# A change to a kernel

A Trainium2 kernel in raw Bass. Each change is traced through the code before it is run; then its result is given, and at the end why.

## The inputs

From the reference program:

~~~python
D_MODEL = 2048
BATCH = 1
SEQ = 256
DEPTH = 2
N_A_LAYERS = DEPTH // 2
N_B_LAYERS = DEPTH - N_A_LAYERS
SSM_EXPAND = 2
D_INNER = SSM_EXPAND * D_MODEL
SSM_HEADDIM = 64
N_SSM_HEADS = D_INNER // SSM_HEADDIM
N_SSM_GROUPS = 8
HEADS_PER_GROUP = N_SSM_HEADS // N_SSM_GROUPS
D_STATE = 128
CONV_W = 4
SSD_CHUNK = 128
GN = N_SSM_GROUPS * D_STATE
CONV_DIM = D_INNER + 2 * GN
D_IN_PROJ = D_INNER + CONV_DIM + N_SSM_HEADS
HEAD_DIM = 64
N_Q_HEADS = D_MODEL // HEAD_DIM
N_KV_HEADS = 8
Q_PER_KV = N_Q_HEADS // N_KV_HEADS
WINDOW = 128
KV_WIDTH = N_KV_HEADS * HEAD_DIM
ROPE_THETA = 10000.0
ATTN_SCALE = 1.0 / math.sqrt(HEAD_DIM)
D_FF = 4 * D_MODEL
DEEPNORM_ALPHA = (2.0 * DEPTH) ** 0.25
DEEPNORM_BETA = (8.0 * DEPTH) ** -0.25
LN_EPS = 1e-5
RMS_EPS = 1e-5
kernel_name = 'yoco_ssd_swa_sink_hybrid'
_drawn_inputs = setup_inputs
def setup_inputs(seed: int = 0) -> dict:
    key = jax.random.key(seed)
    ks = jax.random.split(key, 20)
    f32 = jnp.float32
    nrm = lambda k, shape, scale: jax.random.normal(k, shape, f32) * scale
    x = jax.random.normal(ks[0], (BATCH, SEQ, D_MODEL), f32)
    a_w_in = nrm(ks[1], (N_A_LAYERS, D_MODEL, D_IN_PROJ), D_MODEL ** -0.5)
    a_conv_w = nrm(ks[2], (N_A_LAYERS, CONV_W, CONV_DIM), CONV_W ** -0.5)
    a_conv_b = nrm(ks[3], (N_A_LAYERS, CONV_DIM), 0.02)
    dt0 = jnp.exp(jax.random.uniform(ks[4], (N_A_LAYERS, N_SSM_HEADS), f32,
                                     math.log(1e-3), math.log(1e-1)))
    a_dt_bias = dt0 + jnp.log(-jnp.expm1(-dt0))
    a_A_log = jnp.log(jax.random.uniform(ks[5], (N_A_LAYERS, N_SSM_HEADS), f32, 1.0, 16.0))
    a_D = 1.0 + nrm(ks[6], (N_A_LAYERS, N_SSM_HEADS), 0.1)
    a_norm_w = 1.0 + nrm(ks[7], (N_A_LAYERS, D_INNER), 0.02)
    a_w_out = nrm(ks[8], (N_A_LAYERS, D_INNER, D_MODEL), DEEPNORM_BETA * D_INNER ** -0.5)
    kv_w = jnp.concatenate([
        nrm(ks[9], (D_MODEL, KV_WIDTH), D_MODEL ** -0.5),
        nrm(ks[10], (D_MODEL, KV_WIDTH), DEEPNORM_BETA * D_MODEL ** -0.5)], axis=1)
    b_w_q = nrm(ks[11], (N_B_LAYERS, D_MODEL, N_Q_HEADS * HEAD_DIM), D_MODEL ** -0.5)
    b_sinks = nrm(ks[12], (N_B_LAYERS, N_Q_HEADS), 0.5)
    b_w_o = nrm(ks[13], (N_B_LAYERS, N_Q_HEADS * HEAD_DIM, D_MODEL),
                DEEPNORM_BETA * (N_Q_HEADS * HEAD_DIM) ** -0.5)
    mlp_w1 = nrm(ks[14], (DEPTH, D_MODEL, D_FF), DEEPNORM_BETA * D_MODEL ** -0.5)
    mlp_w2 = nrm(ks[15], (DEPTH, D_FF, D_MODEL), DEEPNORM_BETA * D_FF ** -0.5)
    ln_g = 1.0 + nrm(ks[16], (DEPTH, 2, D_MODEL), 0.02)
    ln_b = nrm(ks[17], (DEPTH, 2, D_MODEL), 0.02)
    return {'x': x, 'a_w_in': a_w_in, 'a_conv_w': a_conv_w, 'a_conv_b': a_conv_b,
            'a_dt_bias': a_dt_bias, 'a_A_log': a_A_log, 'a_D': a_D, 'a_norm_w': a_norm_w,
            'a_w_out': a_w_out, 'kv_w': kv_w, 'b_w_q': b_w_q, 'b_sinks': b_sinks,
            'b_w_o': b_w_o, 'mlp_w1': mlp_w1, 'mlp_w2': mlp_w2, 'ln_g': ln_g, 'ln_b': ln_b}
def setup_inputs(seed=0):
    import zlib
    import numpy as np
    out = dict(_drawn_inputs(seed))
    spreads = {}
    factors = {'a_conv_b': 6.149, 'a_norm_w': 23.728, 'b_sinks': 29.712}
    for name, (base, spread) in spreads.items():
        noise = np.random.default_rng([zlib.crc32(name.encode()), seed]).standard_normal(out[name].shape)
        drawn = base * np.exp(spread * noise) if base else spread * noise
        out[name] = __import__('jax').numpy.asarray(drawn.astype(out[name].dtype))
    for name, factor in factors.items():
        out[name] = (out[name] * factor).astype(out[name].dtype)
    return out
~~~

## The kernel

This version passes the check below. Parts that the changes do not touch are left out, as marked.

~~~python
from collections import defaultdict
from contextlib import contextmanager
import numpy as np
import concourse.bass as bass
from concourse import mybir
F32 = mybir.dt.float32
F32R = mybir.dt.float32r
ACT = mybir.ActivationFunctionType
ALU = mybir.AluOpType
AX = mybir.AxisListType
P = 128
T = 256
NH = T // P
D = 2048
KT = D // P
DI = 4096
NG = 8
GH = 8
HD = 64
GW = GH * HD
DS = 128
NHD = NG * GH
# ... lines 23 to 26 left out
BLK = 512
# ... lines 28 to 31 left out
COL_Z, COL_XS, COL_B, COL_C, COL_DT = 0, DI, 2 * DI, 2 * DI + NG * DS, 2 * DI + 2 * NG * DS
CH = 1024
RAW = 4
RING = 8
# ... lines 36 to 39 left out
K_ID, K_TRI, K_STRI, K_AMASK, K_COS, K_SIN, K_END = 0, 128, 256, 384, 640, 704, 768
# ... lines 41 to 53 left out
    def step(self, sem):
        return 16 if sem in self.by_dma else 1
    def up(self, sem):
        self.n[sem] += 1
        return self.step(sem)
    def now(self, sem, back=0):
        return (self.base[sem] + (self.n[sem] - back)) * self.step(sem)
    def next(self, sem, k=1):
        self.n[sem] += k
        return self.now(sem)
# ... lines 64 to 79 left out
def build(nc, t, out):
    w_hi_done = nc.alloc_semaphore("w_hi_done")
    w_split = nc.alloc_semaphore("w_split")
    w_used = nc.alloc_semaphore("w_used")
    first_hi_done = nc.alloc_semaphore("first_hi_done")
    first_split = nc.alloc_semaphore("first_split")
    zeros_ready = nc.alloc_semaphore("zeros_ready")
    act_hi_done = nc.alloc_semaphore("act_hi_done")
    act_split = nc.alloc_semaphore("act_split")
# ... lines 89 to 128 left out
    full = [nc.alloc_semaphore(f"full{b}") for b in range(8)]
    free = [nc.alloc_semaphore(f"free{b}") for b in range(8)]
    output_ready = nc.alloc_semaphore("output_ready")
    loaded = [nc.alloc_semaphore(f"loaded{s}") for s in range(RAW)]
    ident_in = nc.alloc_semaphore("ident_in")
    consts_in = nc.alloc_semaphore("consts_in")
    vectors_in = nc.alloc_semaphore("vectors_in")
    x_in = [nc.alloc_semaphore(f"x_in{g}") for g in range(4)]
# ... lines 137 to 145 left out
    def place(name, shape, dt=F32, offset=None):
        size = int(np.prod(shape[1:])) * 4
        if offset is None:
            offset = at[0]
            at[0] += (size + 31) // 32 * 32
        return nc.alloc_sbuf_tensor_at(name, shape, dt, offset=offset)
    raw = place("raw", [P, RAW, CH])
    whi = place("whi", [P, RING, CH], F32R)
    wlo = place("wlo", [P, RING, CH], F32R)
    actA = place("actA", [P, KT, 2, T], F32R)
# ... lines 156 to 158 left out
    res_at = at[0]
    res = place("res", [P, NH, D])
    ident = place("ident", [P, P])
# ... lines 162 to 164 left out
    csg = place("csg", [P, 2, NH, GH])
    csb_at = at[0]
    csb = place("csb", [P, GH, T])
    vec = place("vec", [P, V_END])
    cw, nw = vec[:, V_CONV:V_CONV + NG * 30], vec[:, V_NORM:V_NORM + DI // P]
    lng, lnb = [vec[:, v:v + 4 * KT].rearrange("p (a t) -> p a t", a=4) for v in (V_LNG, V_LNB)]
    sink = vec[:, V_SINK:V_SINK + 32]
    dtb, alg, Dsk = [vec[:, V_HEAD + i * NHD:V_HEAD + (i + 1) * NHD] for i in range(3)]
    cwg = place("cwg", [P, 2, 30])
    dt = place("dt", [P, NH, NHD])
    te = place("te", [P, NHD])
    ecs = place("ecs", [P, NHD])
    cosb = place("cosb", [P, NH, 32])
    sinb = place("sinb", [P, NH, 32])
    small = place("small", [P, 112])
    scr = (at[0] + 31) // 32 * 32
    space = nc.sbuf_usable_end - scr
    def region(start, limit):
        pos = [start]
        def put(name, shape, dtype=F32):
            x = place(name, shape, dtype, pos[0])
            pos[0] += (int(np.prod(shape[1:])) * 4 + 31) // 32 * 32
            assert pos[0] <= limit, (name, pos[0] - limit)
            return x
        return put
    end = nc.sbuf_usable_end
    put = region(res_at, res_at + NH * D * 4)
# ... lines 192 to 198 stand in the diff
    xh = put("xh", [P, 2, T])
    thb = put("thb", [P, 2, T])
    yb = put("yb", [P, NH, GW])
    zs = put("zs", [P, NH, GW])
# ... lines 203 to 205 left out
    put = region(y_at, y_at + KT * 2 * T * 4)
    kst = put("kst", [P, K_END])
    eA = put("eA", [P, NHD])
    dv = put("dv", [P, 12, NH * NHD])
    dth = place("dth", [P, 2, T], F32, y_at + 16 * 1024)
    cst = place("cst", [P, T], F32, y_at + 24 * 1024)
    assert y_at + 16 * 1024 > y_at + 4 * (K_END + NHD + 12 * P)
    act1 = place("act1", [P, KT, 2, T], F32R, scr)
    hf_early = place("hf_early", [P, 2, BLK], F32, y_at + 28 * 1024)
    gb = place("gb", [P, 2, D], F32, scr)
    put = region(scr + 2 * D * 4, end)
# ... lines 217 to 219 left out
    hf = put("hf", [P, 2, BLK])
    ftok = put("ftok", [P, NH, BLK])
    put = region(scr + 2 * D * 4, end)
    ropeA = put("ropeA", [P, BLK])
    ropeB = put("ropeB", [P, BLK])
    qtok = put("qtok", [P, NH, BLK])
    kz = put("kz", [P, KV, T])
    vtok = place("vtok", [P, NH, BLK], F32, csb_at)
    put = region(scr, scr + 2 * D * 4)
# ... lines 229 to 231 left out
    ps = nc.alloc_psum_tensor("ps", [P, 8, BLK], F32)
# ... lines 233 to 236 left out
    mx, mm_, nm, sb_, es, rs, den, rinv = [small[:, 64 + 4 * i:68 + 4 * i] for i in range(8)]
    def column_chunk(w, r, c, n=BLK):
        rows = CH // n * P
        return w[bass.ds(r, rows), bass.ds(c, n)].rearrange("(k p) n -> p k n", p=P)
# ... lines 241 to 247 stand in the diff
        for r in range(8):
            yield t["w_in"], r * 2 * P, COL_Z + g * GW, BLK
    def slab_chunks(w, row):
        for nb in range(4):
            for r in range(8):
                yield w, row + r * 2 * P, nb * BLK, BLK
    def mlp_chunks(layer, s, first=False):
        if first:
            for r in range(8):
                yield t["w1"][layer], r * 2 * P, s * D, BLK
        for i in range(4 if first else 0, 16):
            for r in range(2):
                yield t["w1"][layer], r * CH, s * D + i * P, P
        yield from slab_chunks(t["w2"][layer], s * D)
    block = nc.Block()
    with block:
        @block.sync
        def _(e):
            C = Counts(e, by_dma)
            n = [0]
            def load(w, r, c, cols, also_next=False, wait=True):
# ... lines 269 to 271 left out
                s = n[0] % RAW
                e.dma_start(
                    raw[:, s, :].rearrange("p (k n) -> p k n", n=cols), column_chunk(w, r, c, cols)).then_inc(
                        loaded[s], C.up(loaded[s]))
                n[0] += 1
            def load_group(g):
# ... lines 278 to 298 stand in the diff
            load_first_group()
            before = dict(C.n)
            load_group(1)
            with C.loop(3, before, 2) as i:
                for b in range(2):
                    load_group(2 * i + 2 + b)
            for half in range(2):
                for args in slab_chunks(t["w_out"], half * D):
                    load(*args)
            def mlp(layer):
                for args in mlp_chunks(layer, 0, first=True):
# ... lines 310 to 314 left out
            for w, blocks in ((t["kv_w"], 2), (t["w_q"], 2)):
                for nb in range(blocks):
                    for r in range(8):
                        load(w, r * 2 * P, nb * BLK, BLK)
            rest = [("o", nb, c) for nb, c in OUT_AFTER_UNITS] + [("o", nb, c) for nb in (2, 3) for c in range(8)]
            for kind, nb, r in FILLS[2:] + rest:
                load(t["w_q"] if kind == "q" else t["w_o"], r * 2 * P, nb * BLK, BLK)
            mlp(1)
            for h, cols in OUTPUT_PIECES:
                e.wait_ge(output_ready, C.next(output_ready))
                e.dma_start(out[0, h * P:(h + 1) * P, cols], res[:, h, cols]).then_inc(out_done, C.up(out_done))
            e.wait_ge(out_done, C.now(out_done))
        @block.tensor
        def _(e):
# ... lines 329 to 332 left out
            def fill(b, counted=True):
                emptied(b)
                C.n[free[b]] += counted
            def chunk():
# ... lines 337 to 357 stand in the diff
                            inside[kt]()
                        e.matmul(ps[:, b, :], whi[:, s, k * P:(k + 1) * P],
                                 act[:, kt, :, :].rearrange("p a n -> p (a n)"), start=(kt == 0), stop=False)
                    slots.append(s)
                    for half in (range(2) if lo_last and h else () if lo_last else (h,)):
                        for k in range(8):
                            kt = 8 * half + k
                            last = e.matmul(ps[:, b, T:2 * T], wlo[:, slots[half], k * P:(k + 1) * P], act[:, kt, 0, :],
                                            start=False, stop=(kt == KT - 1))
                        last.then_inc(w_used, C.up(w_used))
            def column_chunk_products(b0, act, c, ready=0, inside={}, second_half=None):
                if ready:
                    e.wait_ge(act_split, C.next(act_split, ready))
                s = chunk()
                order = [(k, h) for h in range(NH) for k in range(2)] if second_half else [
                    (k, h) for k in range(2) for h in range(NH)]
                for i, (k, h) in enumerate(order):
                    if i in inside:
                        inside[i]()
                    if i == 2 and second_half:
                        second_half()
                    kt = 2 * c + k
                    w = slice(k * BLK, (k + 1) * BLK)
                    tk = slice(h * P, (h + 1) * P)
                    e.matmul(ps[:, b0 + h, :], act[:, kt, 0, tk], whi[:, s, w], start=(kt == 0), stop=False)
                    e.matmul(ps[:, b0 + h, :], act[:, kt, 0, tk], wlo[:, s, w], start=False, stop=False)
                    last = e.matmul(ps[:, b0 + h, :], act[:, kt, 1, tk], whi[:, s, w], start=False, stop=(kt == KT - 1))
                last.then_inc(w_used, C.up(w_used))
            def column_block(b0, act, ready=None, after=None):
                if (ready or {}).get(0, 0) == 4:
                    e.wait_ge(act_split, C.next(act_split, 4))
                    ready = {4: 4}
# ... lines 390 to 395 left out
            def column_block_by_halves(b0, act, ready=((), ()), after=((), ())):
                slots = []
                for h in range(NH):
                    fill(b0 + h)
                    tk = slice(h * P, (h + 1) * P)
                    for c in range(8):
                        if c in ready[h]:
                            e.wait_ge(act_split, C.next(act_split, ready[h][c]))
                        if h == 0:
                            slots.append(chunk())
                        for k in range(2):
                            kt = 2 * c + k
                            w = slice(k * BLK, (k + 1) * BLK)
                            hi_w, lo_w = whi[:, slots[c], w], wlo[:, slots[c], w]
                            e.matmul(ps[:, b0 + h, :], act[:, kt, 0, tk], hi_w, start=(kt == 0), stop=False)
                            e.matmul(ps[:, b0 + h, :], act[:, kt, 0, tk], lo_w, start=False, stop=False)
                            last = e.matmul(ps[:, b0 + h, :], act[:, kt, 1, tk], hi_w, start=False, stop=(kt == KT - 1))
                        if h:
                            last.then_inc(w_used, C.up(w_used))
                        elif c == 7:
                            last.then_inc(half_done, C.up(half_done))
                        if c in after[h]:
                            after[h][c]()
            def slab(act, ready=None, after=None, by_halves=None):
                for nb in range(3 if by_halves else 4):
                    column_block(2 * (nb % 2), act, ready if nb == 0 else None, after if nb == 0 else None)
                if by_halves:
                    column_block_by_halves(2, act, after=((), by_halves))
            def transposes(b, tiles, counted=True):
                fill(b, counted)
# ... lines 426 to 447 stand in the diff
                e.wait_ge(consts_in, C.next(consts_in))
                fill(4)
                for c in range(NH):
                    last = e.matmul(ps[:, 4, c * NHD:(c + 1) * NHD], kst[:, K_TRI:K_TRI + P],
                                    dv[:, 11, c * NHD:(c + 1) * NHD], start=True, stop=True)
                last.then_inc(full[4], C.up(full[4]))
                fill(5)
                e.matmul(ps[:, 5, 0:NHD], kst[:, K_STRI:K_STRI + P], dv[:, 11, 0:NHD],
                                       start=True, stop=True).then_inc(full[5], C.up(full[5]))
            def cs_transposes():
                e.wait_ge(cs_ready, C.next(cs_ready))
                fill(6)
                for c in range(NH):
                    last = e.transpose(ps[0:NHD, 6, c * P:(c + 1) * P], cs[:, c, :], ident[:, :])
                last.then_inc(full[6], C.up(full[6]))
            def s1(par):
# ... lines 464 to 466 left out
                fill(6)
# ... lines 468 to 470 left out
            def intra(c, b):
                e.wait_ge(m_ready, C.next(m_ready))
                fill(b)
                for h in range(GH):
                    for a in range(2):
                        last = e.matmul(ps[a * HD:(a + 1) * HD, b, h * HD:(h + 1) * HD],
                                        em[:, c, h * P + a * HD:h * P + (a + 1) * HD],
                                        xdt[:, c, h * HD:(h + 1) * HD], start=True, stop=True)
                last.then_inc(full[b], C.up(full[b]))
            def s4():
                e.wait_ge(xdt_ready, C.next(xdt_ready))
                fill(4)
# ... lines 483 to 485 left out
                s4()
                intra(1, 7)
            def s67():
                for c in range(NH):
# ... lines 490 to 499 stand in the diff
                column_block(2, actA, after={0: [dt_transposes], 4: [dt_sums], 6: [cs_transposes]})
            def group(par, prev):
                pieces = {0: lambda: s1(prev), 3: s4_both}
                for i in range(6):
                    row_tile(i % 2, actA)
# ... lines 505 to 508 left out
                column_block(2, actA, after={5: [s67]})
# ... lines 510 to 515 left out
            def norm_transposes(h, g):
                e.wait_ge(normed[h], C.next(normed[h]))
                transposes(4 + g, [res[:, h, (4 * g + i) * P:(4 * g + i + 1) * P] for i in range(4)],
                           counted=False)
# ... lines 520 to 522 left out
            slab(actA, ready={0: 1, 2: 1, 4: 1, 6: 1},
                 after={3: [s4], 5: [lambda: intra(1, 7)], 7: [s67]})
            slab(act1, ready={0: 1, 2: 1, 4: 1, 6: 1}, by_halves=during(0))
# ... lines 526 to 558 left out
            def scores(b, c, j):
# ... lines 560 to 563 left out
                for i in range(4):
                    rows, bank, k = slice((i % 2) * HD, (i % 2 + 1) * HD), 4 + i % 2, (i // 2) * w
                    last = e.matmul(ps[:, bank, k:k + w], qT[rows, 2 * j + i // 2, c * P:(c + 1) * P], kz[rows, kv, 0:w],
                                    start=True, stop=True)
                    if i >= 2:
                        last.then_inc(full[bank], C.up(full[bank]))
            def p_transposes(c):
# ... lines 571 to 575 left out
                for k in range(4 * (1 + c)):
                    head, at = (k // 2, k % 2 * P) if c else (k, 0)
                    for a in range(2):
                        tk = slice(a * HD, (a + 1) * HD)
                        last = e.transpose(ps[:, 6 + a, k * HD:(k + 1) * HD], pb[tk, head, at:at + P], ident[tk, tk])
                        if k == 4 * (1 + c) - 1:
                            last.then_inc(full[6 + a], C.up(full[6 + a]))
            def values(b, c, j):
# ... lines 584 to 586 left out
                for t in range(2):
                    for kc in range(1 + c):
                        for a in range(2):
                            last = e.matmul(ps[a * HD:(a + 1) * HD, 6, t * P:(t + 1) * P],
                                            vtok[:, kc, kv * HD:(kv + 1) * HD],
                                            pT[:, (1 + c) * (2 * t + a) + kc, :], start=(kc == 0), stop=(kc == c))
                last.then_inc(full[6], C.up(full[6]))
# ... lines 594 to 606 left out
            def attention():
                fills = iter(FILLS)
                def filler(inside={}):
                    kind, nb, c = next(fills)
# ... lines 611 to 648 left out
        def _(e):
            C = Counts(e, by_dma)
            C.n[w_used] = -1
            def split_weights():
                i = C.n[w_hi_done]
                if i < TOTAL:
                    s, r = i % RING, i % RAW
                    e.wait_ge(loaded[r], C.next(loaded[r]))
                    e.activation(whi[:, s, :], raw[:, r, :], ACT.Copy).then_inc(w_hi_done, C.up(w_hi_done))
            def step():
                C.n[w_used] += 1
                if C.n[w_hi_done] < TOTAL and C.any(w_used, back=RING - 1 - LEAD):
                    e.wait_ge(w_used, C.now(w_used, back=RING - 1 - LEAD))
                split_weights()
            def products():
                e.wait_ge(w_used, C.now(w_used))
            def hi(dst, src):
                e.activation(dst, src, ACT.Copy).then_inc(act_hi_done, C.up(act_hi_done))
# ... lines 667 to 686 stand in the diff
                e.activation(amask[:, :, :].rearrange("p a n -> p (a n)"), kst[:, K_AMASK:K_AMASK + 2 * P], ACT.Copy)
                e.wait_ge(vectors_in, C.next(vectors_in))
                e.activation(eA[:, :], alg[:, :], ACT.Exp)
            def dt_cross(used):
                e.wait_ge(w_used, used)
                e.activation(dth[:, 0, :], ps[:, 4, T:2 * T], ACT.Copy).then_inc(cross_out, C.up(cross_out))
# ... lines 693 to 696 left out
            def dt_decays():
# ... lines 698 to 700 left out
                e.activation(te[:, :], ps[:, 5, 0:NHD], ACT.Exp).then_inc(free[5], C.up(free[5]))
            def dt_cs2():
                e.wait_ge(full[6], C.next(full[6]))
                e.activation(cst[0:NHD, :], ps[0:NHD, 6, 0:T], ACT.Copy).then_inc(free[6], C.up(free[6]))
                e.wait_ge(free[6], C.now(free[6]))
                e.activation(var, ident[:, 0:2], ACT.Copy, scale=0.0).then_inc(cs_turned, C.up(cs_turned))
            def cross(i, used=None):
                if used is None:
                    products()
                else:
                    e.wait_ge(w_used, used)
                e.activation(xpad[:, i % 2, 3:3 + T], ps[:, i % 2, T:2 * T], ACT.Copy).then_inc(
                    cross_out, C.up(cross_out))
# ... lines 714 to 717 left out
            def tanh(i):
                e.wait_ge(conv_done, C.next(conv_done))
                e.activation(thb[:, i % 2, :], xh[:, i % 2, :], ACT.Tanh).then_inc(tanh_done, C.up(tanh_done))
# ... lines 721 to 728 left out
            def decay(c, par):
# ... lines 730 to 732 left out
                for h in range(GH):
                    last = e.activation(em[:, c, h * P:(h + 1) * P], csb[:, h, c * P:(c + 1) * P], ACT.Relu,
                                        bias=csg[:, par, c, h:h + 1], scale=-1.0)
                last.then_inc(clamped, C.up(clamped))
# ... lines 737 to 745 left out
            def scale_y():
                e.wait_ge(rstd_ready, C.next(rstd_ready))
                for c in range(NH):
                    e.activation(xdt[:, c, :], yb[:, c, :], ACT.Copy, scale=rstd[:, c:c + 1]).then_inc(
# ... lines 750 to 784 stand in the diff
                for _ in range(4):
                    step()
                C.n[full[4]] += 1
                dt_decays()
# ... lines 789 to 793 left out
            def hi_y(half, g):
                act = act1 if half else actA
                hi(act[:, 4 * g:4 * g + 4, 0, :], yT[:, 16 * half + 4 * g:16 * half + 4 * g + 4, :])
            def group(par, last=False):
# ... lines 798 to 801 left out
                cross(0)
                step()
                decay(0, par)
                tanh(0)
                a1()
                step()
                cross(1)
# ... lines 809 to 843 left out
            group(0, last=True)
# ... lines 845 to 860 left out
            step()
            step()
            e.wait_ge(yT_done, C.next(yT_done))
            for g in range(4):
# ... lines 865 to 871 stand in the diff
                e.wait_ge(act_split, C.now(act_split))
                for i in range(4):
                    kt = 4 * g + i
                    last = e.activation(buf[:, g % 2, i * P:(i + 1) * P], ps[:, bank, i * P:(i + 1) * P], ACT.Identity,
                                        bias=lnb[:, l, kt:kt + 1], scale=lng[:, l, kt:kt + 1])
                last.then_inc(act_affine, C.up(act_affine))
                e.wait_ge(act_affine, C.now(act_affine))
                normed_hi(h, g, buf)
            def normed_hi(h, g, buf):
                hi(actA[:, 4 * g:4 * g + 4, 0, h * P:(h + 1) * P],
# ... lines 882 to 886 left out
            def norm(l, buf):
# ... lines 888 to 894 left out
                C.n[act_split] += 1
# ... lines 896 to 944 left out
            def kz_out(h):
                e.wait_ge(full[6 + h], C.next(full[6 + h]))
                for j in range(2):
                    rows = slice(j * HD, (j + 1) * HD)
                    last = e.activation(kz[rows, :, h * P:(h + 1) * P].rearrange("p (t j) n -> p t j n", j=2)[:, :, j, :],
                                        tiles(6 + h)[rows, :, :], ACT.Copy)
                last.then_inc(free[6 + h], C.up(free[6 + h]))
                if h:
                    e.wait_ge(free[7], C.now(free[7]))
                    e.activation(var, ident[:, 0:2], ACT.Copy, scale=0.0).then_inc(keys_out, C.up(keys_out))
            def qT_out(h):
                e.wait_ge(full[7 - h], C.next(full[7 - h]))
                e.activation(qT[:, :, h * P:(h + 1) * P], tiles(7 - h), ACT.Copy).then_inc(
# ... lines 958 to 970 left out
            def scale_p(c):
                e.wait_ge(sums_ready, C.next(sums_ready))
                w = T if c else P
                for i in range(4):
                    last = e.activation(pb[:, i, 0:w], pb[:, i, 0:w], ACT.Copy, scale=rinv[:, i:i + 1])
                last.then_inc(p_scaled, C.up(p_scaled))
# ... lines 977 to 983 left out
            def o_hi(b, c, j):
                kt = 2 * (2 * b + j)
# ... lines 986 to 1027 left out
        def _(e):
            C = Counts(e, by_dma)
            C.n[w_used] = -1
            def split_weights():
                i = C.n[w_split]
                if i < TOTAL:
                    s, r = i % RING, i % RAW
                    e.wait_ge(w_hi_done, C.next(w_hi_done))
                    e.tensor_tensor(wlo[:, s, :], raw[:, r, :], whi[:, s, :].bitcast(F32), ALU.subtract).then_inc(
                        w_split, C.up(w_split))
            def step():
                C.n[w_used] += 1
                split_weights()
            def products():
                e.wait_ge(w_used, C.now(w_used))
            def lo(dst, src, hi_part, done=act_split):
                e.wait_ge(act_hi_done, C.next(act_hi_done))
                e.tensor_tensor(dst, src, hi_part.bitcast(F32), ALU.subtract).then_inc(done, C.up(done))
            def tiles(b):
                return ps[:, b, :].rearrange("p (t n) -> p t n", n=P)
            def heads(x, n=GH):
                return x.rearrange("p (h d) -> p h d", h=n)
# ... lines 1050 to 1060 stand in the diff
                for cols, hi_done, split in ((slice(0, BLK), first_hi_done, first_split), (slice(BLK, CH), w_hi_done, w_split)):
                    e.wait_ge(hi_done, C.next(hi_done))
                    e.tensor_tensor(wlo[:, 0, cols], raw[:, 0, cols], whi[:, 0, cols].bitcast(F32), ALU.subtract).then_inc(
# ... lines 1064 to 1073 stand in the diff
                e.wait_ge(dve_step, C.now(dve_step))
            def rotations_out():
                e.wait_ge(consts_in, C.next(consts_in))
                e.tensor_copy(cosb[:, :, :].rearrange("p c n -> p (c n)"), kst[:, K_COS:K_COS + 64])
# ... lines 1078 to 1084 left out
            def softplus():
                e.wait_ge(full[5], C.next(full[5]))
                e.tensor_tensor(v.rearrange("p (c h) -> p c h", c=NH),
                                ps[:, 5, 0:2 * P].rearrange("p (c n) -> p c n", c=NH)[:, :, NHD:2 * NHD],
                                dtb[:, :].unsqueeze(1).broadcast_to([P, NH, NHD]), ALU.add).then_inc(
# ... lines 1090 to 1113 left out
                e.scalar_tensor_tensor(
                    dv[:, 11, :].rearrange("p (c h) -> p c h", c=NH), dt[:, :, :], -1.0,
                    eA[:, :].unsqueeze(1).broadcast_to([P, NH, NHD]), ALU.mult, ALU.mult).then_inc(dt_ready, C.up(dt_ready))
            def dt_sums():
                e.wait_ge(full[4], C.next(full[4]))
                e.tensor_copy(cs[:, :, :].rearrange("p c h -> p (c h)"), ps[:, 4, 0:2 * NHD]).then_inc(
# ... lines 1120 to 1126 left out
            def conv_sum(i):
                x = i % 2
                e.wait_ge(cross_out, C.next(cross_out))
                e.tensor_tensor(xpad[:, x, 3:3 + T], ps[:, x, 0:T], xpad[:, x, 3:3 + T], ALU.add).then_inc(
                    free[x], C.up(free[x]))
            def conv(i, par, summed=False):
                x = i % 2
                w = [cwg[:, par, i * 5 + k:i * 5 + k + 1] for k in range(5)]
                if not summed:
                    conv_sum(i)
                e.wait_ge(free[x], C.now(free[x]))
                e.tensor_scalar(xh[:, x, :], xpad[:, x, 3:3 + T], w[3], w[4], ALU.mult, ALU.add).then_inc(
                    dve_step, C.up(dve_step))
                e.wait_ge(dve_step, C.now(dve_step))
                for k in (2, 1):
                    e.scalar_tensor_tensor(xh[:, x, :], xpad[:, x, k:k + T], w[k], xh[:, x, :], ALU.mult, ALU.add).then_inc(
                        dve_step, C.up(dve_step))
                    e.wait_ge(dve_step, C.now(dve_step))
                e.scalar_tensor_tensor(xh[:, x, :], xpad[:, x, 0:T], w[0], xh[:, x, :], ALU.mult, ALU.add).then_inc(
                    conv_done, C.up(conv_done))
            def silu(i, par):
                e.wait_ge(tanh_done, C.next(tanh_done))
                e.scalar_tensor_tensor(xT[:, par, i, :], thb[:, i % 2, :], 1.0, xh[:, i % 2, :],
                                                  ALU.add, ALU.mult).then_inc(xT_ready, C.up(xT_ready))
# ... lines 1151 to 1195 left out
            def d8(c, g):
                e.wait_ge(full[4 + c], C.next(full[4 + c]))
                e.tensor_tensor(
                    yT[:, bass.ds(4 * g, 4), c * P:(c + 1) * P], tiles(4 + c),
                    nw[:, bass.ds(4 * g, 4)].unsqueeze(2).broadcast_to([P, 4, P]), ALU.mult).then_inc(
                        free[4 + c], C.up(free[4 + c]))
# ... lines 1202 to 1238 stand in the diff
                step()
                step()
                dt_sums()
                rotations_out()
                for _ in range(6):
                    step()
            def lo_y(half, g):
                act = act1 if half else actA
                lo(act[:, 4 * g:4 * g + 4, 1, :], yT[:, 16 * half + 4 * g:16 * half + 4 * g + 4, :],
                   act[:, 4 * g:4 * g + 4, 0, :])
            def group(g, par, last=False):
# ... lines 1250 to 1255 left out
                conv(0, par)
# ... lines 1257 to 1260 left out
                conv(1, par)
                silu(0, par)
# ... lines 1263 to 1317 left out
            def block_stats(nb, h):
                b = 2 * (nb % 2) + h
                e.wait_ge(free[b], C.now(free[b]))
                e.bn_stats(bst[:, h, nb * 6:(nb + 1) * 6], res[:, h, nb * BLK:(nb + 1) * BLK]).then_inc(
# ... lines 1322 to 1356 left out
            def half_statistics(h, slab_end):
                if h == 0:
                    e.wait_ge(half_done, C.next(half_done))
                else:
                    e.wait_ge(w_used, slab_end)
# ... lines 1362 to 1366 left out
            def affine(l, h, g, buf):
                e.wait_ge(full[4 + g], C.next(full[4 + g]))
                e.wait_ge(act_split, C.now(act_split))
                for i in range(4):
                    kt = 4 * g + i
                    last = e.tensor_scalar(buf[:, g % 2, i * P:(i + 1) * P], ps[:, 4 + g, i * P:(i + 1) * P],
                                           lng[:, l, kt:kt + 1], lnb[:, l, kt:kt + 1], ALU.mult, ALU.add)
                last.then_inc(dve_affine, C.up(dve_affine))
                e.wait_ge(dve_affine, C.now(dve_affine))
            def normed_lo(h, g, buf, by_act=True):
                if by_act:
                    C.n[full[4 + g]] += 1
                tk = slice(h * P, (h + 1) * P)
# ... lines 1380 to 1411 left out
            def residual(k):
                h, nb, part = k // 8, k // 2 % 4, k % 2
                cols = slice(nb * BLK, (nb + 1) * BLK)
# ... lines 1415 to 1418 left out
                if part == 0:
                    e.scalar_tensor_tensor(r, r, ALPHA, gb[:, 0, cols], ALU.mult, ALU.mult).then_inc(
# ... lines 1421 to 1529 left out
            def q_rope(b0, used, halves=range(NH)):
                e.wait_ge(w_used, used)
# ... lines 1532 to 1561 left out
            def o_lo(b, c, j):
                kt, tk = 2 * (2 * b + j), slice(c * P, (c + 1) * P)
                lo(actB[:, kt:kt + 2, 1, tk], ps[:, 6, 0:T].rearrange("p (t n) -> p t n", n=P),
                   actB[:, kt:kt + 2, 0, tk], o_split)
            def attention(used):
                taken = iter(FILLS)
                def next_step():
                    kind, nb, c = next(taken)
# ... lines 1570 to 1601 left out
            for i in range(2, 8):
                step()
                if i == 2:
                    e.wait_ge(act_split, C.now(act_split))
# ... lines 1606 to 1643 left out
        def _(e):
# ... lines 1645 to 1669 left out
            e.dma_start(cs_rows[:, :], cst[0:NHD, :]).then_inc(rows_out, C.up(rows_out))
# ... lines 1671 to 1680 left out
            def gains(l):
                for i, src in enumerate((t["ln_g"], t["ln_b"])):
                    e.dma_start(gb[:, i, :], src[l // 2, l % 2:l % 2 + 1, :].broadcast_to([P, D])).then_inc(
                        gains_in, C.up(gains_in))
            norm_rstd()
            e.wait_ge(w_used, C.next(w_used, 2 + NG * GROUP_CHUNKS + 2 * SLAB_CHUNKS))
# ... lines 1687 to 1691 left out
            for a in range(2):
                own, other = slice(a * HD, (a + 1) * HD), slice((1 - a) * HD, (2 - a) * HD)
                e.dma_start(kz[other, a::2, :], kz[own, a::2, :]).then_inc(keys_doubled, C.up(keys_doubled))
            e.wait_ge(o_split, C.next(o_split, 4 * QB))
            e.wait_ge(res_ready, C.next(res_ready))
            gains(2)
            norm_rstd()
# ... lines 1699 to 1705 stand in the diff
    c = np.zeros((P, K_END), np.float32)
    c[:, K_ID:K_ID + P] = np.eye(P)
    c[:, K_TRI:K_TRI + P] = i[:, None] <= i[None, :]
    c[:, K_STRI:K_STRI + P] = i[:, None] > i[None, :]
    c[:, K_AMASK:K_AMASK + P] = np.where(i[None, :] > i[:, None], 0.0, NEG)
    c[:, K_AMASK + P:K_AMASK + 2 * P] = np.where(i[None, :] <= i[:, None], 0.0, NEG)
    freq = np.float32(10000.0) ** (-np.arange(0, HD, 2, dtype=np.float32) / np.float32(HD))
    ang = np.arange(T, dtype=np.float32)[:, None] * freq[None, :]
    for h in range(NH):
        c[:, K_COS + 32 * h:K_COS + 32 * h + 32] = np.cos(ang[h * P:(h + 1) * P])
        c[:, K_SIN + 32 * h:K_SIN + 32 * h + 32] = np.sin(ang[h * P:(h + 1) * P])
    return c
def vectors(a):
    def by_channel(v):
        return v.reshape(-1, P).T
    conv = np.concatenate([a["a_conv_w"][0], a["a_conv_b"]]).reshape(5, 48, P)
    xs, b, c = conv[:, 0:32].reshape(5, NG, 4, P), conv[:, 32:40].reshape(5, NG, 1, P), conv[:, 40:48].reshape(5, NG, 1, P)
    v = np.zeros((P, V_END), np.float32)
    v[:, V_CONV:V_NORM] = np.concatenate([b, c, xs], axis=2).transpose(3, 1, 2, 0).reshape(P, -1)
    v[:, V_NORM:V_LNG] = by_channel(a["a_norm_w"])
    v[:, V_LNG:V_LNB] = by_channel(a["ln_g"])
    v[:, V_LNB:V_SINK] = by_channel(a["ln_b"])
    v[:, V_SINK:V_HEAD] = a["b_sinks"]
    v[:, V_HEAD:V_END] = np.concatenate([a["a_dt_bias"], a["a_A_log"], a["a_D"]], axis=1)
    return v
_INS = ["x", "a_w_in", "a_w_out", "kv_w", "b_w_q", "b_w_o", "mlp_w1", "mlp_w2", "ln_g", "ln_b"]
def kernel(**inputs):
# ... lines 1733 to 1735 left out
    arrays, ap = {}, {}
    for name in _INS:
        a = np.ascontiguousarray(inputs[name])
        arrays[f"in_{name}"] = a
# ... lines 1740 to 1750 stand in the diff
    r = run_bass_kernel_spmd(nc, [arrays], core_ids=[0])
    return r.results[0]["out_0"]
~~~

## The check

Each version is built for the chip and then run in the instruction-level simulator with its race detector on. The run must end, and the outputs must be finite and agree with the reference within bounds. A version can fail by a data race, a semaphore race, a deadlock, NaN or inf, wrong values, a read of memory that it has not written, or a refusal by the build. The simulator fills memory that was never written with NaN and refuses most reads of bytes that still belong to an earlier tile.

## Change 1, to the kernel above

~~~diff
--- before.py
+++ after.py
@@ -192,7 +192,7 @@
     em = put("em", [P, NH, GH * P])
     xdt = put("xdt", [P, NH, GW])
     xD = put("xD", [P, NH, GW])
-    xin = place("xin", [P, NH, D], F32, res_at)
+    xin = place("xin", [P, KT, T], F32, res_at)
     put = region(scr, end)
     xT = put("xT", [P, 2, 6, T])
     xpad = put("xpad", [P, 2, 3 + T + 1])
@@ -241,7 +241,9 @@
     def group_chunks(g, first=False):
         cols = [COL_B + g * DS, COL_C + g * DS] + [COL_XS + g * GW + i * P for i in range(4)]
         if first:
-            cols.insert(2, COL_DT - NHD)
+            for q in range(4):
+                yield t["w_in"], q * BLK, cols[2], 2 * P
+            cols = [COL_DT - NHD] + cols[4:] + cols[:2]
         for c in cols:
             for r in range(2):
                 yield t["w_in"], r * CH, c, P
@@ -278,21 +280,18 @@
                 for k, args in enumerate(group_chunks(g)):
                     load(*args, also_next=(k == 11), wait=(k != 12))
             def load_x(g):
-                cols = slice(g * BLK, (g + 1) * BLK)
-                e.dma_start(xin[:, :, cols], t["x"][0, :, cols].rearrange("(h p) n -> p h n", p=P)).then_inc(
+                e.dma_start(xin[:, 4 * g:4 * g + 4, :], t["x_by_channel"][4 * g:4 * g + 4].rearrange("k p n -> p k n")).then_inc(
                     x_in[g], C.up(x_in[g]))
             def load_first_group():
                 load_x(0)
-                e.dma_start(ident[:, :], t["consts"][:, K_ID:K_ID + P]).then_inc(ident_in, C.up(ident_in))
                 for k, args in enumerate(group_chunks(0, first=True)):
                     load(*args)
-                    if k == 0:
-                        load_x(1)
-                        load_x(2)
-                    if k == 1:
-                        load_x(3)
+                    if k < 3:
+                        load_x(k + 1)
+                    if k == 3:
                         e.dma_start(vec[:, :], t["vectors"]).then_inc(vectors_in, C.up(vectors_in))
-                        e.wait_ge(x_in[2], C.now(x_in[2]))
+                    if k == 2 * RAW - 2:
+                        e.dma_start(ident[:, :], t["consts"][:, K_ID:K_ID + P]).then_inc(ident_in, C.up(ident_in))
                     if k == 2 * RAW - 1:
                         e.dma_start(kst[:, K_TRI:], t["consts"][:, K_TRI:]).then_inc(consts_in, C.up(consts_in))
             C.n[w_split] = 1 - RAW
@@ -337,21 +336,36 @@
                 s = C.n[w_split] % RING
                 e.wait_ge(w_split, C.next(w_split))
                 return s
-            def row_tile(b, act, ready={}, inside={}, first=False, lo_last=True):
+            def first_two_row_tiles(act):
+                fill(0)
+                fill(1)
+                for q in range(4):
+                    e.wait_ge(act_split, C.next(act_split))
+                    if q == 0:
+                        s = 0
+                        e.wait_ge(first_split, C.next(first_split))
+                    else:
+                        s = chunk()
+                    for k in range(4):
+                        if q == 0 and k == 2:
+                            s = chunk()
+                        for b in range(2):
+                            e.matmul(ps[:, b, :], whi[:, s, (2 * k + b) * P:(2 * k + b + 1) * P],
+                                     act[:, 4 * q + k, :, :].rearrange("p a n -> p (a n)"), start=(q == k == 0), stop=False)
+                    for k in range(4):
+                        for b in range(2):
+                            last = e.matmul(ps[:, b, T:2 * T], wlo[:, s, (2 * k + b) * P:(2 * k + b + 1) * P],
+                                            act[:, 4 * q + k, 0, :], start=False, stop=(q == k == 3))
+                    last.then_inc(w_used, C.up(w_used))
+            def row_tile(b, act, ready={}, inside={}, lo_last=True):
                 if 0 in ready:
                     e.wait_ge(act_split, C.next(act_split, ready[0]))
                 fill(b)
                 slots = []
                 for h in range(2):
-                    if first and h == 0:
-                        s = 0
-                        e.wait_ge(first_split, C.next(first_split))
-                    else:
-                        s = chunk()
+                    s = chunk()
                     for k in range(8):
                         kt = 8 * h + k
-                        if first and kt == 4:
-                            s = chunk()
                         if kt and kt in ready:
                             e.wait_ge(act_split, C.next(act_split, ready[kt]))
                         if kt in inside:
@@ -426,22 +440,14 @@
                 for i, x in enumerate(tiles):
                     last = e.transpose(ps[:, b, i * P:(i + 1) * P], x, ident[:, :])
                 last.then_inc(full[b], C.up(full[b]))
-            def x_transposes(g):
-                e.wait_ge(x_in[g], C.next(x_in[g]))
-                for h in range(NH):
-                    transposes(2 + (2 * g + h) % 6,
-                               [xin[:, h, (4 * g + i) * P:(4 * g + i + 1) * P] for i in range(4)], counted=False)
             def zero_products(n):
                 for _ in range(n):
                     e.matmul(ps[:, 1, 0:P], st[:, 0:P], st[:, 0:P], start=True, stop=True)
             e.wait_ge(zeros_ready, C.next(zeros_ready))
-            zero_products(12)
-            e.wait_ge(ident_in, C.next(ident_in))
-            x_transposes(0)
-            zero_products(8)
-            x_transposes(1)
+            zero_products(20)
             def dt_transposes():
                 e.wait_ge(dt_summed, C.next(dt_summed))
+                e.wait_ge(ident_in, C.next(ident_in))
                 transposes(5, [dth[:, 1, c * P:(c + 1) * P] for c in range(NH)])
             def dt_sums():
                 e.wait_ge(dt_ready, C.next(dt_ready))
@@ -490,10 +496,8 @@
                     e.wait_ge(y_normed, C.next(y_normed))
                     transposes(4 + c, [xdt[:, c, i * P:(i + 1) * P] for i in range(4)])
             def first_group():
-                row_tile(0, actA, ready={0: 2, 4: 2, 8: 2, 12: 2}, first=True, lo_last=False,
-                         inside={2: lambda: x_transposes(2), 7: lambda: x_transposes(3)})
+                first_two_row_tiles(actA)
                 C.n[xT_ready] += 6
-                row_tile(1, actA, lo_last=False)
                 row_tile(4, actA, lo_last=False)
                 for i in range(4):
                     row_tile(i % 2, actA, lo_last=i > 0)
@@ -667,20 +671,17 @@
             def tiles(b):
                 return ps[:, b, :].rearrange("p (t n) -> p t n", n=P)
             def x_hi(g):
-                for h in range(NH):
-                    b = 2 + (2 * g + h) % 6
-                    e.wait_ge(full[b], C.next(full[b]))
-                    hi(actA[:, 4 * g:4 * g + 4, 0, h * P:(h + 1) * P], tiles(b))
+                e.wait_ge(x_in[g], C.next(x_in[g]))
+                hi(actA[:, 4 * g:4 * g + 4, 0, :], xin[:, 4 * g:4 * g + 4, :])
             def split_first_chunk():
                 e.wait_ge(loaded[0], C.next(loaded[0]))
                 e.activation(whi[:, 0, 0:BLK], raw[:, 0, 0:BLK], ACT.Copy).then_inc(first_hi_done, C.up(first_hi_done))
                 e.activation(whi[:, 0, BLK:CH], raw[:, 0, BLK:CH], ACT.Copy).then_inc(w_hi_done, C.up(w_hi_done))
             x_hi(0)
             split_first_chunk()
-            x_hi(1)
-            x_hi(2)
-            split_weights()
-            x_hi(3)
+            for g in range(1, 4):
+                x_hi(g)
+                split_weights()
             def constants_out():
                 e.wait_ge(consts_in, C.next(consts_in))
                 e.activation(tri[:, :], kst[:, K_TRI:K_TRI + P], ACT.Copy)
@@ -750,35 +751,33 @@
                         y_normed, C.up(y_normed))
             def first_group():
                 split_weights()
-                cross(0, 2)
                 split_weights()
-                split_weights()
-                cross(1, 4)
-                split_weights()
+                cross(2, 4)
+                cross(3, 4)
+                step()
+                tanh(2)
+                step()
+                dt_cross(6)
+                step()
+                tanh(3)
+                step()
+                step()
+                cross(4, 8)
+                step()
+                tanh(4)
+                step()
+                constants_out()
+                cross(5, 10)
+                step()
+                tanh(5)
+                step()
+                cross(0, 12)
                 step()
                 tanh(0)
                 step()
-                dt_cross(6)
+                cross(1, 14)
                 step()
                 tanh(1)
-                step()
-                step()
-                cross(2, 8)
-                step()
-                tanh(2)
-                step()
-                constants_out()
-                cross(3, 10)
-                step()
-                tanh(3)
-                step()
-                cross(4, 12)
-                step()
-                tanh(4)
-                step()
-                cross(5, 14)
-                step()
-                tanh(5)
                 step()
                 step()
                 dt_exp()
@@ -865,7 +864,7 @@
                 hi_y(1, g)
             for _ in range(2 * SLAB_CHUNKS - 9 - 6):
                 step()
-            C.n[act_split] += 2 * 8
+            C.n[act_split] += 4 + 8
             def affine(l, h, g, buf):
                 bank = 4 + g
                 e.wait_ge(full[bank], C.next(full[bank]))
@@ -1050,11 +1049,7 @@
             def per_head(x, g):
                 return x[:, bass.ds(g * GH, GH)].unsqueeze(2).broadcast_to([P, GH, HD])
             def x_lo(g):
-                for h in range(NH):
-                    b = 2 + (2 * g + h) % 6
-                    e.wait_ge(full[b], C.next(full[b]))
-                    tk = slice(h * P, (h + 1) * P)
-                    lo(actA[:, 4 * g:4 * g + 4, 1, tk], tiles(b), actA[:, 4 * g:4 * g + 4, 0, tk])
+                lo(actA[:, 4 * g:4 * g + 4, 1, :], xin[:, 4 * g:4 * g + 4, :], actA[:, 4 * g:4 * g + 4, 0, :])
             e.memset(st[:, 0:P], 0.0).then_inc(zeros_ready, C.up(zeros_ready))
             e.memset(xpad[:, :, 0:3], 0.0)
             def split_first_chunk():
@@ -1064,10 +1059,9 @@
                         split, C.up(split))
             x_lo(0)
             split_first_chunk()
-            x_lo(1)
-            x_lo(2)
-            split_weights()
-            x_lo(3)
+            for g in range(1, 4):
+                x_lo(g)
+                split_weights()
             def vectors_out():
                 e.wait_ge(vectors_in, C.next(vectors_in))
                 e.tensor_scalar(cw, cw, 0.5, None, ALU.mult).then_inc(dve_step, C.up(dve_step))
@@ -1202,37 +1196,36 @@
             def first_group():
                 vectors_out()
                 split_weights()
-                split_weights()
-                conv_sum(0)
                 e.tensor_copy(cwg[:, 0, :], cw[:, 0:30]).then_inc(dve_step, C.up(dve_step))
                 e.wait_ge(dve_step, C.now(dve_step))
-                conv(0, 0, summed=True)
                 split_weights()
-                split_weights()
-                conv(1, 0)
-                step()
-                silu(0, 0)
+                conv_sum(2)
+                conv_sum(3)
+                conv(2, 0, summed=True)
+                step()
+                conv(3, 0, summed=True)
+                silu(2, 0)
                 step()
                 step()
                 dt_add()
-                silu(1, 0)
-                step()
-                step()
-                conv(2, 0)
-                step()
-                step()
-                silu(2, 0)
-                conv(3, 0)
-                step()
-                step()
                 silu(3, 0)
+                step()
+                step()
                 conv(4, 0)
                 step()
                 step()
                 silu(4, 0)
                 conv(5, 0)
                 step()
+                step()
                 silu(5, 0)
+                conv(0, 0)
+                step()
+                step()
+                silu(0, 0)
+                conv(1, 0)
+                step()
+                silu(1, 0)
                 step()
                 step()
                 softplus()
@@ -1699,7 +1692,7 @@
             e.wait_ge(res_ready, C.next(res_ready))
             gains(3)
             norm_rstd()
-FULLS = {0: {4: 26, 5: 27, 6: 10, 7: 9}, 2: {4: 46, 5: 47, 6: 52, 7: 35}}
+FULLS = {0: {4: 25, 5: 26, 6: 9, 7: 8}, 2: {4: 45, 5: 46, 6: 51, 7: 34}}
 TOTAL = 2 + NG * GROUP_CHUNKS + 2 * SLAB_CHUNKS + 8 * 2 * SLAB_CHUNKS + 16 + 32 + 32
 def constants():
     i = np.arange(P)
@@ -1740,11 +1733,13 @@
         ap[name] = nc.dram_tensor(f"in_{name}", a.shape, mybir.dt.from_np(a.dtype), kind="ExternalInput").ap()
     arrays["in_consts"] = constants()
     arrays["in_vectors"] = vectors({name: np.asarray(a) for name, a in inputs.items()})
+    arrays["in_x_by_channel"] = np.ascontiguousarray(np.asarray(inputs["x"])[0].T.reshape(KT, P, T))
+    by_channel = nc.dram_tensor("in_x_by_channel", (KT, P, T), F32, kind="ExternalInput").ap()
     packed = nc.dram_tensor("in_vectors", (P, V_END), F32, kind="ExternalInput").ap()
     consts = nc.dram_tensor("in_consts", (P, K_END), F32, kind="ExternalInput").ap()
     out = nc.dram_tensor("out_0", (1, T, D), F32, kind="ExternalOutput").ap()
     build(nc, {
-        "consts": consts, "vectors": packed, "x": ap["x"], "w_in": ap["a_w_in"][0], "w_out": ap["a_w_out"][0],
+        "consts": consts, "vectors": packed, "x_by_channel": by_channel, "x": ap["x"], "w_in": ap["a_w_in"][0], "w_out": ap["a_w_out"][0],
         "kv_w": ap["kv_w"], "w_q": ap["b_w_q"][0], "w_o": ap["b_w_o"][0], "w1": ap["mlp_w1"], "w2": ap["mlp_w2"],
         "ln_g": ap["ln_g"], "ln_b": ap["ln_b"],
     }, out)
~~~

### Trace

1. The hunks, in order.
- `xin` becomes `[P, KT, T]` at `res_at`.
- `group_chunks(first)`: four chunks 256 columns wide, then a new column order.
- Sync engine: `load_x` reads `x_by_channel`; the `x_in`, `vec` and `ident` issue points move; the `x_in[2]` wait goes.
- PE: `first_two_row_tiles` on banks 0 and 1; `first` leaves `row_tile`.
- PE: `x_transposes` goes; 20 zero products in bank 1; the `ident_in` wait moves into `dt_transposes`.
- PE `first_group` calls the new routine.
- ACT: `x_hi` reads `xin`; splits interleave; `first_group` is reordered.
- ACT: `C.n[act_split] += 4 + 8`.
- DVE: `x_lo`, splits and `first_group` likewise.
- `FULLS[..]` drop by one for banks 4 to 7.
- Host: the input `in_x_by_channel`.

2. `xin`: 16·256 = 4096 floats per partition, equal to the old 2·2048, so it fills exactly the `res` range and its 16 KiB. The host array is `x[0].T.reshape(KT, P, T)`, so entry (k, p, n) is channel 128k+p of token n. `"k p n -> p k n"` puts that in `xin[p, 4g+k, n]`, and `hi(actA[:, 4g:4g+4, 0, :], ...)` copies it to the layout the transposes used to make. DMA queues deliver whole 256-float rows. Shapes agree at [P, 4, 256].

3. Chunks. `cols` is B, C, XS0, XS1, XS2, XS3. The new list is four chunks at `cols[2]` (XS0 and XS1 together), then DT, XS2, XS3, B, C at two each: 4 + 10 = 14, as before (7·2). `TOTAL` therefore stands. `column_chunk` with n=256 takes 1024/256·128 = 512 rows; `q * BLK` steps 512. In raw, block k, column half b lies at (2k+b)·P, which is what the PE slices use, with kt = 4q+k.

4. `first_two_row_tiles`. For q=0, k=0,1 touch columns 0..511 of slot 0, covered by `first_split`; at k=2 `chunk()` waits `w_split` 1 and returns slot 0 again. The lo products follow that, so all 1024 columns of `wlo` are there. q=1,2,3 use slots 1,2,3. `start=(q == k == 0)` is true only for kt=0, for each bank; `stop=(q == k == 3)` only for kt=15. Is `start` on bank 1 harmed by zero products? The Trainium skill's PSUM page says `first_mm` clears the written bits of its bank and overwrites; the first real matmul writes all 512 columns. Matmuls stay in program order. The two groups sit in different banks. Four `w_used` increments, one per chunk: 4 after both tiles, as the two old tiles gave.

5. `act_split`. DVE posts one per `x_lo`: 4. PE waits four times with `C.next(act_split)`. Since DVE's order is x_lo(0), first chunk, then x_lo(g), split g, query q meets its data and then its weights. ACT's offset is 4 for x plus 4·2 for y, which is 12 = `4 + 8`; DVE counts by `C.up`. Closed.

6. `full`. Old banks were 2+(2g+h)%6: 2,3,4,5,6,7,2,3. So banks 4..7 lose one increment each, and every `FULLS` entry falls by exactly one. Waits on both ACT and DVE left with them. Banks 2 and 3 lose two; their uses visible here are paced by `w_used` and `free`. The transposes were `counted=False`, so `free` counts do not move.

7. Order of tiles against convolution index. Banks 0,1 hold XS0, XS1, which are channels 2, 3 of `cwg` (B, C, XS order in `vectors`). Then `row_tile(4)` is DT, and banks 0,1,0,1 hold XS2 (4), XS3 (5), B (0), C (1). ACT: `cross(2, 4)`, `cross(3, 4)`, `dt_cross(6)`, `cross(4, 8)`, `cross(5, 10)`, `cross(0, 12)`, `cross(1, 14)`. All parities match the banks, and the `w_used` numbers match the PE. DVE takes `cross_out` as 2, 3, dt, 4, 5, 0, 1: same order.

8. Split counts. ACT before: 2 + 4 splits, then 14 steps. Now: 4 + 2, then steps 1 (tanh 2), 2, 3 (tanh 3), 4, 5, 6 (tanh 4), 7, 8 (tanh 5), 9, 10 (tanh 0), 11, 12 (tanh 1), 13, 14. DVE: 4 + 2, then 1, 2-3, 4-5, 6-7, 8-9, 10-11, 12, 13-14: 14. Equal totals, so slots and later counts are unmoved.

9. Double buffers. May `cross(4)` overwrite `xpad[0]` while `conv(2)` reads? ACT's `tanh(2)` waits `conv_done` first. `cross(5)` follows `tanh(3)`, `cross(0)` follows `tanh(4)`, `cross(1)` follows `tanh(5)`. `xh[0]`: `conv(4)` follows `silu(2)`, which waited `tanh_done`; `conv(5)` follows `silu(3)`, `conv(0)` follows `silu(4)`, `conv(1)` follows `silu(5)`. `thb`: `tanh(4)` waits `conv_done` of a conv issued after `silu(2)`, with several waited DVE operations between; the other pairs follow the same pattern. `conv_sum(3)` ahead of `conv(2)` touches bank 1 and `xpad[1]` only.

10. Deadlock. Loads 0..3 need no split (`C.n[w_split] = 1 - RAW`), and x(1..3) are issued between them, `vec` after load 3. The first load that can block is 4, on `w_split` 1, which needs only x(0) and chunk 0. `ident` comes after load 6 (`w_split` 3) and consts after load 7 (`w_split` 4); DVE reaches split 3 without either. `vectors_out` needs only `vec`. PE waits `ident_in` after 15 chunks, late enough. `row_tile(0)` for XS2 needs `conv_sum(2)`, B needs `conv(4)` after DVE step 5, itself needing `cross(4, 8)`; chunks 6 and 7 are split by DVE steps 1 and 2. `cross(0, 12)` needs chunk 11 (step 6), `cross(1, 14)` chunk 13 (step 8); both are earlier on DVE and ACT. `silu(5)` after step 9 needs `tanh(5)` after ACT step 8. `conv(0)` needs `cross(0)` after ACT step 9. No cycle.

11. New or moved reads. `ident`: PE's wait in `dt_transposes` comes before its first use. ACT's printed read in `dt_cs2` follows `full[6]`, issued by PE after that wait. DVE reads `xin` without `x_in`, but `lo` waits `act_hi_done`, which ACT posts after waiting `x_in[g]`. ACT writes `em` in `decay` only after waits on `conv_done`, later on DVE than `x_lo(3)`; DVE's `xdt`/`xD` follow `act_hi_done` for ACT's reads of `xin`, and the waited `dve_step` in `vectors_out` for DVE's own. PE no longer reads `xin`.

12. `xT_ready`: the order within six is now 2..5, 0, 1. PE adds 6 at once; the wait inside `s1` is in lines left out, as is the rest of the Pool block. Nothing printed waits for a part of the six.

13. Weighing: every count, bank and slot agrees. The riskiest new access is DVE's direct read of `xin` and the PE's two-bank interleave over slot 0; `e.wait_ge(act_hi_done, ...)` and the `chunk()` at `q == 0 and k == 2` close them. The forecast is a pass, with the remainder on unprinted waits.

Verdict before the run: it passes the check (chance of passing: 86 in 100).

### Result

The version passed the check. It also gave the right result on a Trainium2 chip.

## Why change 1 passed

A near version deadlocked:

~~~text
DeadlockException: Deadlock detected!
simulate(): machine quiescent with 20 timeline(s) still parked — deadlock:
  core 0 I-15210: parked on SemWait { wait: SyncWait { sync_type: semaphore, id: 107, ant_name: Some("act_split"), wait_mode: sem_ge_imm, wait_value: Some(16), wait_reg: None }, receive_overhead_ns: 8 }
  core 0 I-19440: parked on SemWait { wait: SyncWait { sync_type: semaphore, id: 106, ant_name: Some("act_hi_done"), wait_mode: sem_ge_imm, wait_value: Some(13), wait_reg: None }, receive_overhead_ns: 7 }
[cut]
~~~

From that version to this one:

~~~diff
--- before.py
+++ after.py
@@ -865,5 +865,5 @@
             for _ in range(2 * SLAB_CHUNKS - 9 - 6):
                 step()
-            C.n[act_split] += 2 * 8
+            C.n[act_split] += 4 + 8
             def affine(l, h, g, buf):
                 bank = 4 + g
~~~

ACT has to know how many `act_split` increments DVE has posted before `affine` waits on that semaphore. DVE's `lo` posts one per call. The old `x_lo` called it for two token halves in four groups, 8 in all; the new one calls it once per group, 4. The y activations add 4 groups for each of two halves, 8. So ACT's running count at the norm must be 4 + 8 = 12, as `C.n[act_split] += 4 + 8` sets it.

The near version kept `2 * 8`. Its message shows one instruction parked on `act_split` at 16 and another on `act_hi_done` at 13. They are likely ACT's `e.wait_ge(act_split, C.now(act_split))` in `affine` and DVE's wait in `lo`; the message names no engine. Only 12 increments exist by then. DVE can post the 13th only after `act_hi_done` 13, which ACT raises in `normed_hi`, behind its own wait. The cycle follows from the code and agrees with the message; the rule is the code's counting of completions. PE takes the same total: four waits in `first_two_row_tiles`, then `ready={0: 1, 2: 1, 4: 1, 6: 1}` for each of two slabs.

The trace in hindsight. The forecast was right. Step 5 decided it: it counted 4 for x plus 8 for y and matched ACT's offset to 12, the very line the near version got wrong. 

Step 13 ranked other accesses as riskiest, the direct read of `xin` and the interleave over slot 0; the near run points to the `act_split` offset instead. Step 10's point at which a load first blocks rests on the left-out body of `load`. Step 7's dt entry and step 11's statements on `xdt` and `xD` also lean on left-out lines. The result settles these doubts, and step 12's on `xT_ready`, for this version in the simulator; the chip's right result is reported separately.

To carry over. When a change merges several producer calls into one, recount every hand-set offset such as `C.n[act_split] +=` on each engine that later waits on that semaphore, because a count left too high there can wait for increments that sit behind the waiter itself.
